# A change to a kernel

A Trainium2 kernel in Tile. Each change is traced through the code before it is run; then its result is given, and at the end why.

## The inputs

From the reference program:

~~~python
D_MODEL = 1024
BATCH = 1
SEQ = 256
DEPTH = 2
GRID_W = 64
CTX_LEN = 256
N_MIXERS = 2
EPS = 1e-6
NA_HEADS = 16
NA_HEAD_DIM = D_MODEL // NA_HEADS
WIN_H = 8
WIN_W = 16
HG_HEADS = 8
HG_EXPAND = 128
HG_FDIM = HG_HEADS * HG_EXPAND
HG_HEAD_V = D_MODEL // HG_HEADS
CHUNK = 64
D_FF = -(-(8 * D_MODEL) // (3 * 256)) * 256
N_NA_LAYERS = (DEPTH + 1) // 2
N_HG_LAYERS = DEPTH // 2
kernel_name = 'hybrid_na_hgrn2_dit_block'
_drawn_inputs = setup_inputs
def setup_inputs(seed: int = 0) -> dict:
    key = jax.random.key(seed)
    ks = jax.random.split(key, 20)
    f32 = jnp.float32
    def w(k, shape, fan_in):
        return jax.random.normal(k, shape, f32) * fan_in ** -0.5
    def gain(k, shape):
        return 1.0 + 0.02 * jax.random.normal(k, shape, f32)
    return {
        'x': jax.random.normal(ks[0], (BATCH, SEQ, D_MODEL), f32),
        'c': jax.random.normal(ks[1], (BATCH, D_MODEL), f32),
        'ctx': jax.random.normal(ks[2], (BATCH, CTX_LEN, D_MODEL), f32),
        'c_ctx': jax.random.normal(ks[3], (D_MODEL,), f32),
        'ada_w': w(ks[4], (DEPTH, D_MODEL, 6 * D_MODEL), D_MODEL),
        'ada_b': 0.02 * jax.random.normal(ks[5], (DEPTH, 6 * D_MODEL), f32),
        'norm1_g': gain(ks[6], (DEPTH, D_MODEL)),
        'norm2_g': gain(ks[7], (DEPTH, D_MODEL)),
        'na_w_qkv': w(ks[8], (N_NA_LAYERS, D_MODEL, 3 * D_MODEL), D_MODEL),
        'na_w_o': w(ks[9], (N_NA_LAYERS, D_MODEL, D_MODEL), D_MODEL),
        'na_q_gain': gain(ks[10], (N_NA_LAYERS, NA_HEAD_DIM)),
        'na_k_gain': gain(ks[11], (N_NA_LAYERS, NA_HEAD_DIM)),
        'na_rpb': 0.2 * jax.random.normal(ks[12], (N_NA_LAYERS, NA_HEADS, 2 * WIN_H - 1, 2 * WIN_W - 1), f32),
        'hg_w_in': w(ks[13], (N_HG_LAYERS, D_MODEL, 3 * HG_FDIM + 2 * D_MODEL), D_MODEL),
        'hg_lower': 0.5 * jax.random.normal(ks[14], (DEPTH, 2, HG_FDIM), f32),
        'hg_norm_g': gain(ks[15], (N_HG_LAYERS, HG_HEAD_V)),
        'hg_w_o': w(ks[16], (N_HG_LAYERS, D_MODEL, D_MODEL), D_MODEL),
        'ffn_w_in': w(ks[17], (DEPTH, D_MODEL, 2 * D_FF), D_MODEL),
        'ffn_w_out': w(ks[18], (DEPTH, D_FF, D_MODEL), D_FF),
    }
def setup_inputs(seed=0):
    import zlib
    import numpy as np
    out = dict(_drawn_inputs(seed))
    spreads = {}
    factors = {'norm1_g': 6.269,
     'norm2_g': 2.964,
     'na_q_gain': 8.0,
     'na_k_gain': 8.0,
     'na_rpb': 7.759,
     'hg_lower': 5.12,
     'hg_norm_g': 7.36}
    for name, (base, spread) in spreads.items():
        noise = np.random.default_rng([zlib.crc32(name.encode()), seed]).standard_normal(out[name].shape)
        drawn = base * np.exp(spread * noise) if base else spread * noise
        out[name] = jnp.asarray(drawn.astype(out[name].dtype))
    for name, factor in factors.items():
        out[name] = (out[name] * factor).astype(out[name].dtype)
    return out
~~~

## The kernel

This version passes the check below. Parts that the changes do not touch are left out, as marked.

~~~python
from contextlib import ExitStack
import concourse.bass as bass
import concourse.tile as tile
from concourse import mybir
from concourse.masks import make_identity
from concourse._compat import with_exitstack
F32 = mybir.dt.float32
F32R = mybir.dt.float32r
I32 = mybir.dt.int32
U8 = mybir.dt.uint8
AF = mybir.ActivationFunctionType
ALU = mybir.AluOpType
AX = mybir.AxisListType
P = 128
T = 512
D = 1024
KT = D // P
DFF = 2816
NFF = DFF // P
NH = 16
DH = 64
HG = 8
EPS = 1e-6
NEG = -1e30
MAGIC = float(0x5F3759DF)
LAT = slice(0, 256)
CTX = slice(256, 512)
HALVES = ((0, LAT), (1, CTX))
FFN_ADA = ((0, 5), (1, 1), (1, 0), (1, 2), (1, 4), (1, 3))
def cap(ap, off, dims):
    return bass.AP(ap.tensor, ap.offset + off, [list(ap.ap[0])] + [list(d) for d in dims])
class Block:
    def __init__(self, ctx, tc, ins, out):
        self.ctx, self.tc, self.nc, self.out = ctx, tc, tc.nc, out
        for k, v in ins.items():
            setattr(self, "in_" + k, v)
        self.const = self.pool(ctx, "const", 1)
        self.wpool = self.pool(ctx, "wpool", 2)
        self.apool = self.pool(ctx, "apool", 2)
        self.spool = self.pool(ctx, "spool", 2)
        self.psum = ctx.enter_context(tc.tile_pool(name="psum", bufs=2, space=bass.MemoryType.PSUM))
    def pool(self, ctx, name, bufs):
        return ctx.enter_context(self.tc.tile_pool(name=name, bufs=bufs, reuse_waits="tile"))
    def bank(self, tag="mm"):
        return self.psum.tile([P, T], F32, tag=tag, name=tag, bufs=3 if tag == "mm" else 2)
    def mm(self):
        return self.bank("mm")
    def mixed(self):
        self.turn = (getattr(self, "turn", -1) + 1) % 7
        return self.bank(("mm", "ax0", "ax1", "mm", "ax0", "ax1", "mm")[self.turn])
    def setup(self):
        nc, const = self.nc, self.const
        self.eps = const.tile([P, 1], F32, name="eps")
        nc.vector.memset(self.eps, EPS)
        warm = self.spool.tile([P, 1], F32, name="warm", tag="warm")
        nc.scalar.activation(warm, self.eps, AF.Sigmoid)
        self.ident = const.tile([P, P], F32, name="ident")
        make_identity(nc, self.ident)
        self.ones = const.tile([P, P], F32, name="ones")
        nc.gpsimd.memset(self.ones, 1.0)
        self.cs = const.tile([P, KT, 32], F32, name="cs")
        nc.gpsimd.memset(self.cs, 0.0)
        self.pick = const.tile([P, 2, 32], F32, name="pick")
# ... lines 64 to 66 left out
        with ExitStack() as ctx:
            ip = self.pool(ctx, "init", 1)
            crow = ip.tile([16, P], F32, name="crow")
            nc.scalar.dma_start(crow[0:8], self.in_c.rearrange("b (j p) -> (b j) p", p=P))
            nc.scalar.dma_start(crow[8:16], self.in_c_ctx.rearrange("(j p) -> j p", p=P))
            xt = ip.tile([P, 4, D], F32, name="xt")
# ... lines 73 to 75 left out
            rows = ip.tile([P, 2, P], F32, name="rows")
# ... lines 77 to 85 left out
            ss = ip.tile([P, 4], F32, name="ss")
            junk = ip.tile([P, D], mybir.dt.bfloat16, name="junk")
# ... lines 88 to 96 left out
            self.cols = const.tile([P, 2, P], F32, name="cols")
# ... lines 98 to 106 left out
            self.q_gain = const.tile([P, 1], F32, name="q_gain")
            nc.vector.tensor_scalar_mul(self.q_gain, c1[:, 33:34], -(DH**-0.5))
            self.k_gain = c1[:, 34:35]
            self.omlb = const.tile([P, 16], F32, name="omlb")
            self.nomlb = const.tile([P, 16], F32, name="nomlb")
# ... lines 112 to 114 left out
            self.mod = [const.tile([P, 6, KT, 2], F32, name=f"mod{l}") for l in range(2)]
            self.gs = [const.tile([P, 2, KT, 2], F32, name=f"gs{l}") for l in range(2)]
            self.x = [const.tile([P, T], F32, name=f"x{k}") for k in range(KT)]
            self.hh = [const.tile([P, T], F32R, name=f"hh{k}") for k in range(KT)]
            self.hl = [const.tile([P, T], F32R, name=f"hl{k}") for k in range(KT)]
            for k in range(KT):
                if k == 4:
                    yb = self.mixed()
                    for tt in range(4):
                        t = slice(tt * P, (tt + 1) * P)
                        dg = ip.tile([P, P], F32, name="dg")
                        nc.vector.tensor_scalar_mul(dg, self.ident, y[:, tt : tt + 1])
                        nc.tensor.matmul(yb[:, t], self.ones, dg, start=True, stop=True, skip_group_check=True)
                    y0 = ip.tile([P, T], F32, name="y0")
# ... lines 129 to 135 left out
            for i in range(3):
                pool, bufs = (self.wpool, 2) if i < 2 else (ip, 1)
                ws.append(
                    [pool.tile([P, KT, 256], dt, name=n, tag=n, bufs=bufs)
# ... lines 140 to 143 left out
            for qd in range(4):
# ... lines 145 to 154 left out
                if qd < 3:
                    self.ada_first(ip, qd + 1)
                for (raw, wh, wl), banks in zip(ws, self.early):
                    for tt in range(4):
                        i = tt % 2
                        self.toks(
                            banks[tt // 2][:, i * 256 : (i + 1) * 256], (wh, wl), tt, (2 * qd, 2 * qd + 1),
                            qd == 0 and i == 0, qd == 3 and i == 1,
                        )
    def masks(self):
        nc, const = self.nc, self.const
        self.lv = const.tile([P, 6, 32], U8, name="lv")
        with ExitStack() as ctx:
            mp = self.pool(ctx, "mp", 2)
            a = mp.tile([P, 32], I32, name="mka")
            b = mp.tile([P, 32], I32, name="mkb")
            nc.gpsimd.iota(a, pattern=[[1, 32]], base=0, channel_multiplier=0)
            nc.gpsimd.iota(b, pattern=[[0, 32]], base=0, channel_multiplier=1)
            nc.vector.tensor_scalar(b, b, 31, None, op0=ALU.bitwise_and)
            nc.vector.tensor_tensor(a, a, b, op=ALU.bitwise_xor)
            for lg in range(5):
                c = mp.tile([P, 32], I32, name="mkc")
                nc.vector.tensor_scalar(c, a, lg, None, op0=ALU.logical_shift_right)
                nc.vector.tensor_scalar(self.lv[:, lg], c, 1, None, op0=ALU.is_equal)
            nc.vector.tensor_scalar(self.lv[:, 5], a, 0, None, op0=ALU.is_equal)
    def ada_rows(self, tiles, cs=None):
        nc = self.nc
        cs = self.cs if cs is None else cs
        last = len(tiles) - 1 if isinstance(tiles, list) else KT - 1
        ps = self.psum.tile([P, T], F32, tag="ada", name="ada_ps", bufs=1)
        for k, w in enumerate(tiles):
            for j in range(4):
                nc.tensor.matmul(
# ... lines 188 to 195 left out
        row = self.spool.tile([P, 256], F32, name="ada_row", tag="ada_row", bufs=1)
        nc.vector.tensor_copy(row, ps[:, 0:256])
        for b in range(2):
            nc.tensor.transpose(ps[:, 256 + b * P : 256 + (b + 1) * P], row[:, b * P : (b + 1) * P], self.ident)
        return ps[:, 256:512]
    def ada_put(self, l, m, k0, nj, cols, j0):
        nc = self.nc
        mod = self.mod[l][:, m, k0 : k0 + 2 * nj]
        bias = self.ada_b[l][:, m * KT + k0 : m * KT + k0 + 2 * nj]
        nc.vector.tensor_tensor(
            mod.rearrange("p (j b) s -> p j b s", b=2),
            cap(cols, 32 * j0, [[32, nj], [P, 2], [1, 2]]),
            cap(bias, 0, [[2, nj], [1, 2], [0, 2]]),
            op=ALU.add,
        )
        if m in (1, 4):
            g = self.n1g[l] if m == 1 else self.n2g[l]
            nc.vector.scalar_tensor_tensor(
                self.gs[l][:, m // 4, k0 : k0 + 2 * nj],
                mod,
                1.0,
                cap(g, k0, [[1, 2 * nj], [0, 2]]),
                op0=ALU.add,
                op1=ALU.mult,
            )
    def ada_first(self, ip, qd):
        nc = self.nc
        ps = self.psum.tile([P, T], F32, tag="ada", name="ada_ps", bufs=1)
        for k in range(KT):
            w = ip.tile([P, 2, 256], F32, name="ada_first", bufs=18)
# ... lines 226 to 241 left out
        row = self.spool.tile([P, 256], F32, name="ada_row", tag="ada_row", bufs=1)[:, 0:P]
        nc.vector.tensor_copy(row, ps[:, 0:P])
        nc.tensor.transpose(ps[:, 256 : 256 + P], row, self.ident)
        for m in (1, 0):
            mod = self.mod[0][:, m, 2 * qd : 2 * qd + 2]
            nc.vector.tensor_tensor(
                mod,
                cap(ps[:, :], 256 + 64 * m, [[32, 2], [1, 2]]),
                cap(self.ada_b[0], m * KT + 2 * qd, [[1, 2], [0, 2]]),
                op=ALU.add,
            )
        nc.vector.scalar_tensor_tensor(
            self.gs[0][:, 0, 2 * qd : 2 * qd + 2], self.mod[0][:, 1, 2 * qd : 2 * qd + 2], 1.0,
            cap(self.n1g[0], 2 * qd, [[1, 2], [0, 2]]), op0=ALU.add, op1=ALU.mult,
        )
    def ada(self, l, params, pool=None):
        nc = self.nc
        for m in params:
            def tiles():
                for k in range(KT):
                    w = (pool or self.apool).tile([P, D], F32, name="ada_raw", tag="ada_raw")
                    nc.sync.dma_start(w, self.in_ada_w[l, k * P : (k + 1) * P, m * D : (m + 1) * D])
                    yield w
            self.ada_put(l, m, 0, 4, self.ada_rows(tiles()), 0)
    def ada_steps(self, l, params):
        nc = self.nc
        def pair(m, k):
            ws = []
            for e in range(2):
                w = self.apool.tile([P, D], F32, name="ada_raw", tag="ada_raw")
                nc.sync.dma_start(w, self.in_ada_w[l, (k + e) * P : (k + e + 1) * P, m * D : (m + 1) * D])
                ws.append(w)
            return ws
        todo = [(m, k) for m in params for k in range(0, KT, 2)]
        ws, turn = pair(*todo[0]), None
        yield
        for n, (m, k) in enumerate(todo):
            if k == 0:
                ps = self.psum.tile([P, T], F32, tag="ada", name="ada_ps", bufs=1)
            for e, w in enumerate(ws):
                for j in range(4):
                    nc.tensor.matmul(
                        ps[32 * j : 32 * j + 32, 0:256], self.cs[:, k + e, :], w[:, j * 256 : (j + 1) * 256],
                        start=(k + e == 0), stop=(k + e == KT - 1), tile_position=(0, 32 * j), skip_group_check=True,
                    )
            if n < len(todo) - 1:
                ws = pair(*todo[n + 1])
            if k == KT - 2:
                row = self.spool.tile([P, 256], F32, name="ada_row", tag="ada_row", bufs=1)
                nc.vector.tensor_copy(row, ps[:, 0:256])
                yield
                for b in range(2):
                    nc.tensor.transpose(ps[:, 256 + b * P : 256 + (b + 1) * P], row[:, b * P : (b + 1) * P], self.ident)
                self.ada_put(l, m, 0, 4, ps[:, 256:512], 0)
            else:
                yield
    def ada_aside(self, params, pool, eng=None):
        nc = self.nc
        eng = eng or nc.vector
        for l, m in params:
            ns = 1 if l == 1 and m > 1 else 2
            acc = [pool.tile([P, D], F32, name=f"ada_acc{s}", tag=f"ada_acc{s}", bufs=1) for s in range(ns)]
            for k in range(KT):
                w = self.apool.tile([P, D], F32, name="ada_raw", tag="ada_raw")
                nc.sync.dma_start(w, self.in_ada_w[l, k * P : (k + 1) * P, m * D : (m + 1) * D])
                for s in range(ns):
                    c = self.cs[:, k, s : s + 1]
                    if k == 0:
                        eng.tensor_scalar_mul(acc[s], w, c)
                    else:
                        eng.scalar_tensor_tensor(acc[s], w, c, acc[s], op0=ALU.mult, op1=ALU.add)
                if k < KT - 1:
                    yield
            self.ada_put(l, m, 0, 4, self.ada_rows(acc, self.pick), 0)
            yield
    def norm_begin(self):
        self.acc = self.spool.tile([P, T], F32, name="acc", tag="acc", bufs=1)
    def norm_add(self, k, r):
        nc = self.nc
        if k == 0:
            nc.scalar.square(self.acc[:, r], self.x[k][:, r])
            if r.start == 0:
                warm = self.spool.tile([P, 1], F32, name="warm", tag="warm")
                nc.scalar.activation(warm, self.acc[:, 0:1], AF.Abs_reciprocal_sqrt, bias=self.eps, scale=1.0)
            return
        sq = self.spool.tile([P, 256], F32, name="sq", tag="sq")
        nc.scalar.square(sq, self.x[k][:, r])
        if k < KT - 1:
            nc.vector.tensor_tensor(self.acc[:, r], self.acc[:, r], sq, op=ALU.add)
        else:
            self.sq_last = sq
    def norm_end(self, l, which, s, r):
        nc = self.nc
        ps = self.mixed()[:, 0:256]
        nc.tensor.matmul(ps, self.ones, self.acc[:, r], start=True, stop=False)
        nc.tensor.matmul(ps, self.ones, self.sq_last, start=False, stop=True)
        y = self.spool.tile([P, 256], F32, name="rs_y", tag="rs_y")
        z = self.spool.tile([P, 256], F32, name="rs_z", tag="rs_z", bufs=1)
        nc.scalar.activation(y, ps, AF.Abs_reciprocal_sqrt, bias=self.eps, scale=1.0 / D)
# ... lines 341 to 343 left out
        for k in range(KT):
            self.modulate(l, which, k, s, r, y)
    def modulate(self, l, which, k, s, r, y):
        nc = self.nc
        t = self.spool.tile([P, 256], F32, name="ht", tag="ht")
        sh = self.mod[l][:, 3 * which, k, s : s + 1]
        nc.vector.scalar_tensor_tensor(
            t, self.x[k][:, r], self.gs[l][:, which, k, s : s + 1], y, op0=ALU.mult, op1=ALU.mult
        )
        nc.scalar.activation(self.hh[k][:, r], t, AF.Identity, bias=sh, scale=1.0)
        nc.vector.scalar_tensor_tensor(
            self.hl[k][:, r], t, sh, self.hh[k].bitcast(F32)[:, r], op0=ALU.add, op1=ALU.subtract
        )
    def weights_in_ctx(self, ap):
        nc = self.nc
        raw = self.wpool.tile([P, KT, 256], F32, name="w_raw", tag="w_raw")
        nc.sync.dma_start(raw, ap.rearrange("(k p) c -> p k c", p=P))
        for k in range(KT):
            nc.scalar.copy(self.hh[k][:, CTX], raw[:, k])
            nc.vector.tensor_tensor(
                self.hl[k][:, CTX], raw[:, k], self.hh[k].bitcast(F32)[:, CTX], op=ALU.subtract
            )
        return [t[:, CTX] for t in self.hh], [t[:, CTX] for t in self.hl]
    def weights(self, ap, pieces=4, pool=None):
        nc = self.nc
        nk = ap.shape[0] // P
        raw = self.wpool.tile([P, KT, 256], F32, name="w_raw", tag="w_raw")[:, 0:nk]
        wh, wl = [
            pool.tile([P, nk, 256], F32R, name=n + "_own", tag=n + "_own")
            if pool
            else self.wpool.tile([P, KT, 256], F32R, name=n, tag=n)
            for n in ("w_hi", "w_lo")
        ]
        nc.sync.dma_start(raw, ap.rearrange("(k p) c -> p k c", p=P))
        cuts = [nk * i // pieces for i in range(pieces + 1)]
        for a, b in zip(cuts[:-1], cuts[1:]):
            self.split(wh, wl, raw, slice(a, b))
        return wh, wl
    def split(self, wh, wl, raw, ks):
        self.nc.scalar.copy(wh[:, ks], raw[:, ks])
        self.nc.vector.tensor_tensor(wl[:, ks], raw[:, ks], wh.bitcast(F32)[:, ks], op=ALU.subtract)
    def prod(self, out, pairs, start=True, stop=True):
        n = len(pairs)
        for i, ((lh, ll), (rh, rl)) in enumerate(pairs):
            for j, (a, b) in enumerate(((lh, rh), (lh, rl), (ll, rh))):
                self.nc.tensor.matmul(
                    out,
                    a,
                    b,
                    start=(start and i == 0 and j == 0),
                    stop=(stop and i == n - 1 and j == 2),
                    skip_group_check=True,
                )
    def feat(self, out, w, m, r):
        wh, wl = w
        c = slice(m * P, (m + 1) * P)
        self.prod(out, [((wh[:, k, c], wl[:, k, c]), (self.hh[k][:, r], self.hl[k][:, r])) for k in range(KT)])
    def toks(self, out, w, tt, ks=range(KT), start=True, stop=True):
        wh, wl = w
        t = slice(tt * P, (tt + 1) * P)
        self.prod(out, [((self.hh[k][:, t], self.hl[k][:, t]), (wh[:, k], wl[:, k])) for k in ks], start, stop)
    def rsqrt(self, u):
        nc = self.nc
        n = u.shape[1]
        y = self.spool.tile([P, n], F32, name=f"rq_y{n}", tag=f"rq_y{n}")
        b = self.spool.tile([P, n], F32, name=f"rq_b{n}", tag=f"rq_b{n}")
        nc.vector.tensor_scalar(y.bitcast(I32), u.bitcast(I32), -0.5, MAGIC, op0=ALU.mult, op1=ALU.add)
        for _ in range(3):
            nc.vector.tensor_tensor(b, y, y, op=ALU.mult)
            nc.vector.scalar_tensor_tensor(b, b, -0.5, u, op0=ALU.mult, op1=ALU.mult)
            nc.vector.scalar_tensor_tensor(y, b, 1.5, y, op0=ALU.add, op1=ALU.mult)
        return y
    def residual(self, l, which, m, s, r, ps):
        g = self.mod[l][:, 2 + 3 * which, m, s : s + 1]
        self.nc.vector.scalar_tensor_tensor(
            self.x[m][:, r], ps, g, self.x[m][:, r], op0=ALU.mult, op1=ALU.add
        )
    def in_order(self, first):
        ins = [i for i in self.nc.cur_bb.bb.instructions[first:] if i.engine == mybir.EngineType.PE]
        for i, j in zip(ins[:-1], ins[1:]):
            self.tc.add_manual_dep(
                j, i.name, mybir.DependencyInfo(mybir.DependencyClass.NoSync, mybir.DependencyReason.DATA),
                reason="in_order",
            )
    def na(self):
        nc = self.nc
        ctx = ExitStack()
        np_ = self.pool(ctx, "na", 2)
        oh = [np_.tile([P, T], F32R, name=f"oh{k}", bufs=1) for k in range(KT)]
        ol = [np_.tile([P, T], F32R, name=f"ol{k}", bufs=1) for k in range(KT)]
        self.ql = [self.spool.tile([P, T], F32R, name="ql0", tag="acc", bufs=1), np_.tile([P, T], F32R, name="ql1", bufs=1)]
        for a in range(2):
            nc.gpsimd.memset(self.ql[a][64 - 64 * a : 128 - 64 * a].bitcast(F32), 0.0)
        wq = self.in_na_w_qkv[0]
        first = len(nc.cur_bb.bb.instructions)
        banks = {(0, i, b): self.early[i][b] for i in range(3) for b in range(2)}
        done = {}
        blocks = [(g, i) for g in range(1, 4) for i in (2, 0, 1)]
        loaded = {}
        def load(n):
            if n < len(blocks):
                g, i = blocks[n]
                loaded[n] = self.weights(wq[:, i * D + g * 256 : i * D + (g + 1) * 256])
        def pieces():
            load(0)
            for n, (g, i) in enumerate(blocks):
                for tt in range(4):
                    if tt % 2 == 0:
                        banks[g, i, tt // 2] = self.mm()
                    self.toks(banks[g, i, tt // 2][:, tt % 2 * 256 : tt % 2 * 256 + 256], loaded[n], tt)
                    if tt == 0:
                        load(n + 1)
                    yield
            yield from self.ada_steps(0, (2, 4, 3))
        steps = pieces()
        def fill(n):
            for _ in range(n):
                next(steps, None)
        def normed(g, i, b):
            if b == 0:
                done[g, i] = np_.tile([P, 4, 256], F32, name=f"qk_{i}", tag=f"qk_{i}", bufs=1)
            ps = banks[g, i, b]
            sq = np_.tile([P, 8, DH], F32, name="qk_sq", tag="qk_sq", bufs=1)
            pv = ps.rearrange("p (h d) -> p h d", d=DH)
            nc.scalar.square(sq, pv)
            ss = np_.tile([P, 8], F32, name="qk_ss", tag="qk_ss")
            nc.vector.reduce_sum(ss, sq, axis=AX.X)
            nc.vector.tensor_scalar(ss, ss, 1.0 / DH, EPS, op0=ALU.mult, op1=ALU.add)
            y = self.rsqrt(ss)
            nc.vector.tensor_tensor(
                done[g, i][:, 2 * b : 2 * b + 2].rearrange("p i (h d) -> p (i h) d", d=DH),
                pv,
                cap(y[:, :], 0, [[1, 8], [0, DH]]),
                op=ALU.mult,
            )
        def values(g, b):
            if b == 0:
                done[g, 2] = np_.tile([P, 4, 256], F32, name="v", tag="v")
            nc.scalar.copy(done[g, 2][:, 2 * b : 2 * b + 2].rearrange("p i c -> p (i c)"), banks[g, 2, b])
        for i in range(2):
            for b in range(2):
                normed(0, i, b)
        for b in range(2):
            values(0, b)
        fill(2)
        pair = [self.na_pair(np_, pr, done, oh, ol) for pr in range(2 * 4)]
        next(pair[0])
        values(1, 0)
        fill(2)
        values(1, 1)
        for g in range(4):
            one, two = pair[2 * g : 2 * g + 2]
            next(one)
            fill(2)
            next(one)
            fill(2)
            next(two)
            next(one)
            if g < 3:
                for b in range(2):
                    normed(g + 1, 0, b)
            fill(1)
            next(one, None)
            fill(1)
            if g < 3:
                normed(g + 1, 1, 0)
            next(two)
            fill(2)
            if g < 3:
                normed(g + 1, 1, 1)
            next(two)
            fill(1)
            if g < 3:
                next(pair[2 * g + 2])
            next(two)
            fill(1)
            next(two, None)
            if g < 2:
                values(g + 2, 0)
            fill(2)
            if g < 2:
                values(g + 2, 1)
        assert next(steps, steps) is steps
        self.in_order(first)
        self.norm_begin()
        for mc in range(4):
            w = self.weights(self.in_na_w_o[0][:, mc * 256 : (mc + 1) * 256])
            ps = [self.mm() for _ in range(2)]
            for rs in ((slice(0, T),),) if mc < 3 else ((LAT,), (CTX,)):
                for r in rs:
                    for m in range(2):
                        cc = slice(m * P, (m + 1) * P)
                        self.prod(
                            ps[m][:, r],
                            [((w[0][:, k, cc], w[1][:, k, cc]), (oh[k][:, r], ol[k][:, r])) for k in range(KT)],
                        )
                        for s, h in HALVES:
                            if r.start <= h.start < r.stop:
                                self.residual(0, 0, 2 * mc + m, s, h, ps[m][:, h])
                                self.norm_add(2 * mc + m, h)
                    if r.stop == 256 or r.start == 256:
                        self.norm_end(0, 1, r.start // 256, r)
        ctx.close()
    def na_pair(self, np_, pr, done, oh, ol):
        nc = self.nc
        g, j = pr // 2, pr % 2
        qn, v = [done[g, i] for i in range(2)], done[g, 2]
        tb = np_.tile([P, 12 * 64 + 256], F32, name="tb", tag="tb")
        tv = tb[:, 0:768].rearrange("p (a w) -> p a w", w=64)
        nc.gpsimd.memset(tb[:, 768:1024], 0.0)
        rpb = self.in_na_rpb
        for u in range(2):
            q = slice(64 * u, 64 * u + 64)
            for a in range(2):
                off = (2 * pr + a) * 465 + (4 + u) * 31 - 48
# ... lines 559 to 562 left out
        for u in range(2):
            q = slice(64 * u, 64 * u + 64)
            nc.gpsimd.affine_select(
                out=tv[q, :, 0:48], in_=tv[q, :, 0:48], pattern=[[0, 12], [1, 48]], base=8 - 63,
                channel_multiplier=1, compare_op=ALU.is_ge, fill=-NEG,
            )
            nc.gpsimd.affine_select(
                out=tv[q, :, 16:64], in_=tv[q, :, 16:64], pattern=[[0, 12], [-1, 48]], base=63 + 7 - 16,
                channel_multiplier=-1, compare_op=ALU.is_ge, fill=-NEG,
            )
        tps = [self.bank(f"ax{which}") for which in range(2)]
        for which in range(2):
            for tt in range(4):
                nc.tensor.transpose(
                    tps[which][:, tt * P : (tt + 1) * P], qn[which][:, tt, j * P : (j + 1) * P], self.ident
                )
        back = [[P, 4], [-1, P]]
        qs, ks = [], []
        for a in range(2):
            own, other = slice(64 * a, 64 * a + 64), slice(64 - 64 * a, 128 - 64 * a)
            qa = np_.tile([P, T], F32R, name=f"qs{a}", tag=f"qs{a}", bufs=1)
            ka = np_.tile([P, T], F32R, name=f"ks{a}", tag=f"ks{a}", bufs=1)
# ... lines 585 to 589 left out
            for half in (own, other):
                nc.scalar.activation(cap(qa[half], P - 1, back), src, AF.Copy, scale=self.q_gain[own])
            nc.vector.scalar_tensor_tensor(
                cap(self.ql[a][own], P - 1, back), src, self.q_gain[own], cap(qa.bitcast(F32)[own], P - 1, back),
                op0=ALU.mult, op1=ALU.subtract,
            )
            qs.append(qa)
            ks.append(ka)
        yield
        def scores(ps, a, q, kr):
            t = slice(q * P, (q + 1) * P)
            nc.tensor.matmul(ps, qs[a][:, t], ks[a][:, kr], start=True, stop=False, skip_group_check=True)
            nc.tensor.matmul(ps, self.ql[a][:, t], ks[a][:, kr], start=False, stop=True, skip_group_check=True)
        def softmax(src, p, neg, a):
            l = np_.tile([P, 1], F32, name="sm_l", tag=f"sm_l{a}")
            nc.scalar.activation(p, src, AF.Exp, bias=neg, scale=-1.0, accum_out=l)
            nc.vector.reciprocal(l, l)
            nc.vector.tensor_scalar_mul(p, p, l)
        pl = [np_.tile([P, 4, 256], F32, name="pt_l", tag=f"pt_l{a}", bufs=1) for a in range(2)]
        pc = [np_.tile([P, 2, 256], F32, name="pt_c", tag=f"pt_c{a}", bufs=1) for a in range(2)]
        both = [(i, a) for i in range(2) for a in range(2)]
        sbs, ms = {}, {}
        for i, a in both:
            ps = self.bank(f"ax{a}")
            scores(ps, a, i, slice(0, T))
            sb = np_.tile([P, T], F32, name="sb", tag=f"sb{a}")
            m = np_.tile([P, 1], F32, name="sm_m", tag=f"sm_m{a}")
            st = a * 384 + (2 - 2 * i) * 64
            nc.vector.tensor_tensor_reduce(
                out=sb.rearrange("p (a b) -> p a b", a=2),
                in0=ps.rearrange("p (a b) -> p a b", a=2),
                in1=cap(tb[:, :], st, [[768 - st, 2], [1, 256]]),
                op0=ALU.add, op1=ALU.min, scale=1.0, scalar=3e38, accum_out=m,
            )
            sbs[i, a], ms[i, a] = sb, m
        for i, a in both:
            softmax(sbs[i, a], sbs[i, a], ms[i, a], a)
        yield
        for i, a in both:
            tp = self.bank(f"ax{a}")
            for kt in range(4):
                nc.tensor.transpose(tp[:, kt * P : (kt + 1) * P], sbs[i, a][:, kt * P : (kt + 1) * P], self.ident)
            dst = cap(pl[a][:, 0], i * P + P - 1, [[256, 4], [-1, P]])
            src = tp.rearrange("p (k q) -> p k q", q=P)
            if i == 0:
                nc.scalar.copy(dst, src)
            else:
                nc.vector.tensor_copy(dst, src)
        sbc = []
        for a in range(2):
# ... lines 640 to 642 left out
            sb = np_.tile([P, 2, 256], F32, name="sbc", tag=f"sb{a}")
            m = np_.tile([P, 2], F32, name="sm_mc", tag=f"sm_mc{a}")
            nc.vector.tensor_reduce(m, ps.rearrange("p (i k) -> p i k", i=2), axis=AX.X, op=ALU.min)
            for i in range(2):
                softmax(ps[:, i * 256 : (i + 1) * 256], sb[:, i], m[:, i : i + 1], a)
            sbc.append(sb)
        yield
        for a in range(2):
            tp = self.bank(f"ax{a}")
# ... lines 652 to 656 left out
            nc.scalar.copy(
                cap(pc[a][:, 0], P - 1, [[256, 2], [P, 2], [-1, P]]), tp.rearrange("p (k i q) -> p k i q", k=2, i=2)
            )
        yield
        o = self.bank("ax0")
        for part, n, k0 in ((pl, 4, 0), (pc, 2, 2)):
            q = slice(128 * k0, 128 * k0 + 256)
            for kt in range(n):
                for a in range(2):
# ... lines 666 to 670 left out
                    )
        nc.scalar.copy(oh[pr], o)
        nc.vector.tensor_tensor(ol[pr], o, oh[pr].bitcast(F32), op=ALU.subtract)
    def ffn(self, l, r, splits, mid_bufs, after=None, aside=None):
        nc = self.nc
        ctx = ExitStack()
        fp = self.pool(ctx, f"ffn{l}", 2)
        steps = aside(fp) if aside else iter(())
        n = r.stop - r.start
        halves = [h for h in HALVES if h[1].start < r.stop]
        wi, wo = self.in_ffn_w_in[l], self.in_ffn_w_out[l]
        f0 = 0
        for si, nff in enumerate(splits):
            mid = []
            for fc in range(f0, f0 + nff, 2):
                pieces = 8 if fc == 0 else 4
                wa = self.weights(wi[:, fc * P : fc * P + 256], pieces)
                wu = self.weights(wi[:, DFF + fc * P : DFF + fc * P + 256], pieces)
                banks = [(self.mixed()[:, 0:n], self.mixed()[:, 0:n]) for _ in range(2)]
                for h in [h for _, h in halves] if fc == 0 and n == T else [r]:
                    for m in range(2):
                        self.feat(banks[m][0][:, h], wa, m, h)
                        self.feat(banks[m][1][:, h], wu, m, h)
                for m in range(2):
                    pa, pu = banks[m]
                    sa = fp.tile([P, n], F32, name="sa", tag="sa")
                    nc.scalar.activation(sa, pa, AF.Silu)
                    nc.vector.tensor_tensor(sa, sa, pu, op=ALU.mult)
                    mh = fp.tile([P, n], F32R, name="mid_h", tag="mid_h", bufs=mid_bufs)
                    ml = fp.tile([P, n], F32R, name="mid_l", tag="mid_l", bufs=mid_bufs)
                    nc.scalar.copy(mh, sa)
                    nc.vector.tensor_tensor(ml, sa, mh.bitcast(F32), op=ALU.subtract)
                    mid.append((mh, ml))
                for _ in range(3):
                    next(steps, None)
            last = si == len(splits) - 1
            for mc in range(4):
                ps = [self.mixed()[:, 0:n] for _ in range(2)]
                nb = -(-nff // KT)
                cuts = [nff * i // nb for i in range(nb + 1)]
                blocks = list(zip(cuts[:-1], cuts[1:]))
                def block(k0, k1, pool=None):
                    return self.weights(
                        wo[(f0 + k0) * P : (f0 + k1) * P, mc * 256 : (mc + 1) * 256], pool=pool
                    )
                def part(k0, k1, w, m, c):
                    cc = slice(m * P, (m + 1) * P)
                    self.prod(
                        ps[m][:, c],
                        [((w[0][:, i - k0, cc], w[1][:, i - k0, cc]), (mid[i][0][:, c], mid[i][1][:, c]))
                         for i in range(k0, k1)],
                        start=(k0 == 0), stop=(k1 == nff),
                    )
                if last and mc == 3 and n == T:
                    ws = [block(*b, fp) for b in blocks]
                    for s, c in halves:
                        for m in range(2):
                            for b, w in zip(blocks, ws):
                                part(*b, w, m, c)
                            self.residual(l, 1, 2 * mc + m, s, c, ps[m][:, c])
                            after(2 * mc + m, s, c)
                else:
                    for b in blocks:
                        w = block(*b)
                        for m in range(2):
                            part(*b, w, m, slice(0, n))
                    for m in range(2):
                        for s, c in halves:
                            self.residual(l, 1, 2 * mc + m, s, c, ps[m][:, c])
                            if last:
                                after(2 * mc + m, s, c)
                for _ in range(2):
                    next(steps, None)
            f0 += nff
        assert next(steps, steps) is steps
        ctx.close()
    def hgrn(self):
        nc = self.nc
        self.masks()
        yctx, ctx = ExitStack(), ExitStack()
        yp = self.pool(yctx, "hy", 1)
        gp = self.pool(ctx, "hg", 2)
        self.zeros = gp.tile([P, 256], F32, name="zeros", bufs=1)
        nc.gpsimd.memset(self.zeros, 0.0)
        yh = [yp.tile([P, 256], F32R, name=f"yh{k}") for k in range(HG)]
        yl = [yp.tile([P, 256], F32R, name=f"yl{k}") for k in range(HG)]
        wi = self.in_hg_w_in[0]
        for hp in range(4):
            def wblock(i):
                return self.weights(wi[:, i * D + hp * 256 : i * D + (hp + 1) * 256])
            f = [[None, None], [None, None]]
            for d in range(2):
                w = wblock(3 + d)
                banks = [self.mm() for _ in range(2)]
                for r in (LAT, CTX) if hp == 0 and d == 0 else (slice(0, T),):
                    for m in range(2):
                        self.feat(banks[m][:, r], w, m, r)
                for m in range(2):
                    sg = gp.tile([P, T], F32, name=f"sg{d}", tag=f"sg{d}")
                    nc.scalar.activation(sg, banks[m], AF.Sigmoid, scale=-1.0)
                    f[m][d] = sg
            def project(i):
                w = wblock(i)
                if i == 1:
                    v = gp.tile([P, 4, 256], F32, name="hv", tag="hv")
                    for b in range(2):
                        ps = self.mm()
                        for j in range(2):
                            self.toks(ps[:, j * 256 : (j + 1) * 256], w, 2 * b + j)
                        nc.scalar.copy(v[:, 2 * b : 2 * b + 2].rearrange("p i c -> p (i c)"), ps)
                    return v
                ps = self.mm()
                for m in range(2):
                    self.feat(ps[:, m * 256 : (m + 1) * 256], w, m, LAT)
                t = gp.tile([P, T], F32, name=f"qg{i}", tag=f"qg{i}")
# ... lines 786 to 795 left out
            for m in range(2):
# ... lines 797 to 800 left out
                yy = gp.tile([P, 256], F32, name="yy", tag="yy")
# ... lines 802 to 810 left out
        for mc in range(4):
# ... lines 812 to 819 left out
            def part(k, m, start, stop):
                cc = slice(m * P, (m + 1) * P)
                self.prod(banks[m], [((wh[k][:, cc], wl[k][:, cc]), (yh[k], yl[k]))], start, stop)
# ... lines 823 to 836 left out
    def hgrn_head(self, gp, h, m, sg, v, q):
        nc = self.nc
        xq = gp.tile([P, 4, 256], F32, name="xq", tag="xq")
        kc = gp.tile([P, 2, 256], F32, name="kc", tag="kc")
        fl = gp.tile([P, 2, T], F32, name="fl", tag="fl")
# ... lines 842 to 846 left out
        ks = gp.tile([P, 256], F32, name="ks", tag="ks")
# ... lines 848 to 851 left out
        wt = gp.tile([P, 2, 256], F32, name="wt", tag="wt")
# ... lines 853 to 868 left out
        kt = gp.tile([P, 4, P], F32, name="kt", tag="kt")
# ... lines 870 to 878 left out
        st = gp.tile([P, 2, P], F32, name="st", tag="st")
        nc.scalar.copy(st.rearrange("p d c -> p (d c)"), sp[:, 0:256])
        yield None
        dc = gp.tile([P, 2, 32], F32, name="dc", tag="dc")
        x0 = xq[:, 0]
        def within(lvb, lhs, rhs):
            for i in range(2):
                for j in range(4):
                    n = 4 * i + j
                    nc.tensor.matmul(
                        lvb[32 * j : 32 * j + 32, i * 32 : (i + 1) * 32], lhs[:, 32 * n : 32 * n + 32], rhs(n),
                        start=True, stop=True, tile_position=(0, 32 * j), skip_group_check=True,
                    )
        def merge(mk, lvb):
            nc.vector.copy_predicated(
                out=dc,
                mask=self.lv[:, mk : mk + 1, :].broadcast_to([P, 2, 32]),
                data=lvb.rearrange("p (a b) -> p a b", a=2),
            )
# ... lines 898 to 905 left out
        for lg in range(7):
# ... lines 907 to 909 left out
            if lg < 6:
                km = gp.tile([P, 256], F32, name="km", tag=f"km{m}", bufs=1)
# ... lines 912 to 940 left out
            nt = gp.tile([P, 2, 2 * nb], F32, name=f"tot{lg}", tag=f"tot{lg}")
# ... lines 942 to 948 left out
        at = gp.tile([P, 2, 256], F32, name="at", tag="at")
# ... lines 950 to 961 left out
        ss = gp.tile([P, 2], F32, name="o_ss", tag="o_ss")
        sq = gp.tile([P, 2, P], F32, name="o_sq", tag="o_sq", bufs=1)
# ... lines 964 to 968 left out
        else:
            y = gp.tile([P, 2], F32, name="o_y", tag="o_y")
            b = gp.tile([P, 2], F32, name="o_b", tag="o_b")
# ... lines 972 to 975 left out
        on = gp.tile([P, 256], F32, name="on", tag="on")
# ... lines 977 to 979 left out
    def finish(self, ctx):
        nc = self.nc
        op = self.pool(ctx, "outp", 2)
        self.osb = [op.tile([P, 2, T], F32, name="osb", tag="osb") for _ in range(2)]
# ... lines 984 to 998 left out
    def run(self):
        nc = self.nc
        self.setup()
        self.na_and_ada()
    def na_and_ada(self):
        self.na()
        def after(mt, s, c):
            if mt == 0 and s == 0:
                self.norm_begin()
            self.norm_add(mt, c)
            if mt == KT - 1:
                self.norm_end(1, 0, s, c)
        self.ffn(0, slice(0, T), (12, 10), 14, after, lambda pool: self.ada_aside(FFN_ADA, pool))
        self.hgrn()
        with ExitStack() as ctx:
            self.ffn(1, LAT, (NFF,), NFF, self.finish(ctx))
_NAMES = ['x', 'c', 'ctx', 'c_ctx', 'ada_w', 'ada_b', 'norm1_g', 'norm2_g', 'na_w_qkv', 'na_w_o', 'na_q_gain',
          'na_k_gain', 'na_rpb', 'hg_w_in', 'hg_lower', 'hg_norm_g', 'hg_w_o', 'ffn_w_in', 'ffn_w_out']
@with_exitstack
def hybrid_block_kernel(ctx: ExitStack, tc: tile.TileContext, *args):
    Block(ctx, tc, dict(zip(_NAMES, args[:-1])), args[-1]).run()
_INS = _NAMES
_OUTS = [((1, 256, 1024), 'float32')]
def kernel(**inputs):
# ... lines 1023 to 1029 left out
    for name in _INS:
# ... lines 1031 to 1034 left out
        args.append(nc.dram_tensor(f"in_{name}_dram", a.shape, _mybir.dt.from_np(a.dtype), kind="ExternalInput").ap())
    for i, (shape, dtype) in enumerate(_OUTS):
        dt = _mybir.dt.from_np(_np.dtype(dtype))
        args.append(nc.dram_tensor(f"out_{i}_dram", shape, dt, kind="ExternalOutput").ap())
# ... lines 1039 to 1044 left out
~~~

## The check

Each version is built for the chip and then run in the instruction-level simulator with its race detector on. The run must end, and the outputs must be finite and agree with the reference within bounds. A version can fail by a data race, a semaphore race, a deadlock, NaN or inf, wrong values, a read of memory that it has not written, or a refusal by the build. The simulator fills memory that was never written with NaN and refuses most reads of bytes that still belong to an earlier tile. Tile gives a tile its slot at its first write; tiles of one tag take their slots in the order in which the code first writes them, while other ready work may be reordered; a deadlock over slots is found when the kernel is built. The race detector takes semaphore waits and drains, with what follows from them, as order. Queue order serves between TensorE's matmuls and transposes, except in the row-tile case below; on another engine it does not order a compute instruction's write after an earlier compute instruction's read, whatever the distance. It also counts as data races, when nothing orders them, two engines on one PSUM bank and 32-partition quadrant, reads included; two matmuls from different row tiles of one tiling mode into one bank and quadrant; and two Pool instructions in which different Q7 cores both read or both write the same 16 partitions, the cores being counted from each operand's start partition. A wait on an engine's compute instruction covers its earlier compute instructions. Most reads of SBUF or PSUM bytes last written under another tensor's name are refused, padding included.

## Change 1, to the kernel above

~~~diff
--- before.py
+++ after.py
@@ -402,11 +402,15 @@
         wh, wl = w
         t = slice(tt * P, (tt + 1) * P)
         self.prod(out, [((self.hh[k][:, t], self.hl[k][:, t]), (wh[:, k], wl[:, k])) for k in ks], start, stop)
-    def rsqrt(self, u):
+    def rsqrt(self, u, pool=None):
         nc = self.nc
         n = u.shape[1]
-        y = self.spool.tile([P, n], F32, name=f"rq_y{n}", tag=f"rq_y{n}")
-        b = self.spool.tile([P, n], F32, name=f"rq_b{n}", tag=f"rq_b{n}")
+        y, b = [
+            pool.tile([P, 32], F32, name=f"rq_{x}", tag=f"rq_{x}", bufs=1)[:, 0:n]
+            if pool
+            else self.spool.tile([P, n], F32, name=f"rq_{x}{n}", tag=f"rq_{x}{n}")
+            for x in "yb"
+        ]
         nc.vector.tensor_scalar(y.bitcast(I32), u.bitcast(I32), -0.5, MAGIC, op0=ALU.mult, op1=ALU.add)
         for _ in range(3):
             nc.vector.tensor_tensor(b, y, y, op=ALU.mult)
@@ -444,6 +448,16 @@
             if n < len(blocks):
                 g, i = blocks[n]
                 loaded[n] = self.weights(wq[:, i * D + g * 256 : i * D + (g + 1) * 256])
+        outs = {}
+        def wo_weights(mc):
+            return self.weights(self.in_na_w_o[0][:, mc * 256 : (mc + 1) * 256])
+        def out_sums(mc, m, r, ks):
+            w, cc = outs[mc][0], slice(m * P, (m + 1) * P)
+            self.prod(
+                outs[mc][1 + m][:, r],
+                [((w[0][:, k, cc], w[1][:, k, cc]), (oh[k][:, r], ol[k][:, r])) for k in ks],
+                ks[0] == 0, ks[-1] == KT - 1,
+            )
         def pieces():
             load(0)
             for n, (g, i) in enumerate(blocks):
@@ -454,89 +468,111 @@
                     if tt == 0:
                         load(n + 1)
                     yield
-            yield from self.ada_steps(0, (2, 4, 3))
+            for mc, m in ((0, 0), (0, 1), (1, 0)):
+                if m == 0:
+                    outs[mc] = [wo_weights(mc)]
+                outs[mc].append(self.mm())
+                for ks in (range(3), range(3, 6)):
+                    out_sums(mc, m, slice(0, T), ks)
+                    yield
         steps = pieces()
         def fill(n):
             for _ in range(n):
                 next(steps, None)
-        def normed(g, i, b):
-            if b == 0:
-                done[g, i] = np_.tile([P, 4, 256], F32, name=f"qk_{i}", tag=f"qk_{i}", bufs=1)
-            ps = banks[g, i, b]
-            sq = np_.tile([P, 8, DH], F32, name="qk_sq", tag="qk_sq", bufs=1)
-            pv = ps.rearrange("p (h d) -> p h d", d=DH)
-            nc.scalar.square(sq, pv)
-            ss = np_.tile([P, 8], F32, name="qk_ss", tag="qk_ss")
-            nc.vector.reduce_sum(ss, sq, axis=AX.X)
+        def normed(g, which):
+            todo = [(i, b) for i in which for b in range(2)]
+            n = 8 * len(todo)
+            ss = np_.tile([P, 32], F32, name="qk_ss", tag="qk_ss", bufs=1)[:, 0:n]
+            for e, (i, b) in enumerate(todo):
+                if b == 0:
+                    done[g, i] = np_.tile([P, 4, 256], F32, name=f"qk_{i}", tag=f"qk_{i}", bufs=1)
+                sq = np_.tile([P, 8, DH], F32, name="qk_sq", tag="qk_sq", bufs=1)
+                nc.scalar.square(sq, banks[g, i, b].rearrange("p (h d) -> p h d", d=DH))
+                nc.vector.reduce_sum(ss[:, 8 * e : 8 * e + 8], sq, axis=AX.X)
             nc.vector.tensor_scalar(ss, ss, 1.0 / DH, EPS, op0=ALU.mult, op1=ALU.add)
-            y = self.rsqrt(ss)
-            nc.vector.tensor_tensor(
-                done[g, i][:, 2 * b : 2 * b + 2].rearrange("p i (h d) -> p (i h) d", d=DH),
-                pv,
-                cap(y[:, :], 0, [[1, 8], [0, DH]]),
-                op=ALU.mult,
-            )
+            y = self.rsqrt(ss, np_)
+            for e, (i, b) in enumerate(todo):
+                nc.vector.tensor_tensor(
+                    done[g, i][:, 2 * b : 2 * b + 2].rearrange("p i (h d) -> p (i h) d", d=DH),
+                    banks[g, i, b].rearrange("p (h d) -> p h d", d=DH),
+                    cap(y[:, :], 8 * e, [[1, 8], [0, DH]]),
+                    op=ALU.mult,
+                )
         def values(g, b):
             if b == 0:
                 done[g, 2] = np_.tile([P, 4, 256], F32, name="v", tag="v")
             nc.scalar.copy(done[g, 2][:, 2 * b : 2 * b + 2].rearrange("p i c -> p (i c)"), banks[g, 2, b])
-        for i in range(2):
-            for b in range(2):
-                normed(0, i, b)
+        normed(0, (0, 1))
         for b in range(2):
             values(0, b)
-        fill(2)
+        fill(3)
         pair = [self.na_pair(np_, pr, done, oh, ol) for pr in range(2 * 4)]
         next(pair[0])
-        values(1, 0)
-        fill(2)
-        values(1, 1)
+        fill(1)
+        for b in range(2):
+            values(1, b)
+        fill(1)
+        aside = self.ada_steps(0, (2, 4, 3))
         for g in range(4):
             one, two = pair[2 * g : 2 * g + 2]
             next(one)
             fill(2)
+            if g in (1, 3):
+                next(aside)
             next(one)
-            fill(2)
+            fill(2 if 0 < g < 3 else 1)
+            if g == 3:
+                next(aside)
             next(two)
             next(one)
             if g < 3:
-                for b in range(2):
-                    normed(g + 1, 0, b)
-            fill(1)
+                normed(g + 1, (0,))
+                fill(1)
+            if g in (1, 3):
+                next(aside)
             next(one, None)
             fill(1)
-            if g < 3:
-                normed(g + 1, 1, 0)
             next(two)
             fill(2)
+            if g in (1, 3):
+                next(aside)
             if g < 3:
-                normed(g + 1, 1, 1)
+                normed(g + 1, (1,))
             next(two)
-            fill(1)
+            if g < 2:
+                fill(1)
+            if g > 0:
+                next(aside)
+            next(two)
+            if g < 2:
+                fill(1)
+            if g == 2:
+                next(aside)
             if g < 3:
                 next(pair[2 * g + 2])
-            next(two)
-            fill(1)
             next(two, None)
             if g < 2:
-                values(g + 2, 0)
-            fill(2)
-            if g < 2:
-                values(g + 2, 1)
+                fill(2)
+                for b in range(2):
+                    values(g + 2, b)
+            if g == 2:
+                next(aside)
+            if g == 0:
+                next(aside)
         assert next(steps, steps) is steps
+        assert next(aside, aside) is aside
         self.in_order(first)
         self.norm_begin()
         for mc in range(4):
-            w = self.weights(self.in_na_w_o[0][:, mc * 256 : (mc + 1) * 256])
-            ps = [self.mm() for _ in range(2)]
+            if mc > 1:
+                outs[mc] = [wo_weights(mc), self.mm(), self.mm()]
+            elif mc == 1:
+                outs[mc].append(self.mm())
+            ps = outs[mc][1:]
             for rs in ((slice(0, T),),) if mc < 3 else ((LAT,), (CTX,)):
                 for r in rs:
                     for m in range(2):
-                        cc = slice(m * P, (m + 1) * P)
-                        self.prod(
-                            ps[m][:, r],
-                            [((w[0][:, k, cc], w[1][:, k, cc]), (oh[k][:, r], ol[k][:, r])) for k in range(KT)],
-                        )
+                        out_sums(mc, m, r, range(6 if 2 * mc + m < 3 else 0, KT))
                         for s, h in HALVES:
                             if r.start <= h.start < r.stop:
                                 self.residual(0, 0, 2 * mc + m, s, h, ps[m][:, h])
~~~

### Trace

1. The diff, hunk by hunk.
- `rsqrt` gains `pool`. With a pool, `y` and `b` become 32-column tiles `rq_y`, `rq_b` with `bufs=1`, cut to `[:, 0:n]`.
- `outs`, `wo_weights` and `out_sums` are new. They touch tags `w_raw`/`w_hi`/`w_lo`, `mm` banks and `oh`/`ol`.
- `pieces()` ends in six partial output-projection steps in place of `ada_steps`.
- `normed` takes a tuple of indices and batches them over one `qk_ss` of 32 columns, `bufs=1`.
- The schedule of `fill`, `next(pair)` and `values` is rewritten, and `aside = self.ada_steps(0, (2, 4, 3))` is stepped by hand.
- The closing projection loop reuses `outs` and completes the partial sums.

2. Generator counts. `pieces` yields 9 × 4 = 36 times for blocks and 3 × 2 = 6 for projections, 42 in all. Fills: 3+1+1 = 5 before the loop; g=0: 2+1+1+1+2+1+1+2 = 11; g=1: 2+2+1+1+2+1+1+2 = 12; g=2: 2+2+1+1+2 = 8; g=3: 2+1+1+2 = 6. The sum is 42, so `assert next(steps, steps) is steps` meets an ended generator.

`ada_steps` yields once up front and once for each of 12 pairs, 13 in all. `next(aside)` runs once at g=0, 4 times at g=1, 3 at g=2 and 5 at g=3: 13. The assert's own `next` then runs the last transposes and `ada_put` for m=3, ahead of `self.in_order(first)`. No bare `next` raises StopIteration.

`na_pair` has four yields and so needs five calls. `one` gets its first as `pair[2*g+2]` (or before the loop), then four more; `two` gets four `next(two)` and `next(two, None)`. Both finish inside their g.

3. `mm` slots: three banks, and PE order is pinned by `in_order`. Can a new bank wait on a reader that itself needs a later matmul? Number the piece steps k=1..42; banks open at odd k.
- Start: all early banks are read by `normed(0, (0, 1))` and `values(0, b)` before k=1. k=1..4 fill B1 and B2; `values(1, b)` reads both; k=5 opens B3.
- g=0: k=6..8 complete B3 and B4, then `normed(1, (0,))` reads them. k=9..12 complete B5 and B6, where B6 reuses B3's slot, already read; `normed(1, (1,))` follows. k=13..16 complete B7 and B8 before `values(2, b)`.
- g=1: k=17..20 complete B9 and B10 before `normed(2, (0,))`; k=24 ends B12 before `normed(2, (1,))`; k=28 ends B14 before `values(3, b)`.
- g=2: k=29..32, then `normed(3, (0,))`; k=33..36, then `normed(3, (1,))`.
- g=3: k=37, 39 and 41 open O1, O2, O3, replacing B16, B17, B18, all read.

Every bank is complete when its reader is written, and each replaced bank's readers precede the new write. No cycle appears.

4. Closing loop. mc=0 finishes O1 and O2 and their residuals. mc=1 appends O4, which needs O1. mc=2 takes O5 and O6, needing O2 and O3; mc=3 takes O7 and O8, needing O4 and O5. Each predecessor's `residual` is already written. Weights: `outs[0]` and `outs[1]` fill both slots of `w_hi`/`w_lo`; `loaded[8]` was last read at k=36, before `wo_weights(1)` at k=41; `wo_weights(2)` follows mc=0's last use. This closes.

5. Do the split sums add up? `out_sums` passes `ks[0] == 0, ks[-1] == KT - 1`. For (0,0), (0,1) and (1,0): range(3) starts; range(3, 6) neither starts nor stops; `range(6 if 2 * mc + m < 3 else 0, KT)` is 6..7, which only stops. The Trainium skill's PSUM page says a start clears bits over its own bank and written quadrants; O1..O3 hold separate banks, and the ada matmuls start in the `ada` bank. The partial sums survive. At mc=3 each half runs all eight k, the CTX start clearing bits after LAT is complete.

6. Are `oh[0..5]` written before k=37? `oh[5]` and `ol[5]` come from pair 5's last stage, `next(two, None)` at g=2; k=37 is in g=3. `out_sums` reads `oh[6]` and `oh[7]` only in the closing loop. All reads follow their writes.

7. Moved `next(pair[2 * g + 2])`: it now follows `two`'s fourth stage. `qs`/`ks` have `bufs=1`; the printed second stage reads them and the left-out lines of the third stage may. Both precede the rewrite. `tps` are read in the first stage itself, so `ax0` is free for `o`. The new pair reads `done[g+1, 0..2]`, all written by then.

`qk_0`, `qk_1` with `bufs=1`: `normed(g + 1, (0,))` follows `two`'s first stage, which holds the old tiles' transposes. `v` with two slots: `values(g + 2)` comes after `next(two, None)`, the last reader of group g.

8. New `normed`/`rsqrt`. With n=32 or 16, `reduce_sum` fills `ss[:, 8*e : 8*e+8]` for every e, covering 0..n before `tensor_scalar` reads. The scalar op writes all of `y`, and `b` is written before it is read. `cap(y[:, :], 8 * e, ...)` starts from the slice's offset and partition step, and e ≤ 3 stays within 32 columns. `.bitcast` on a slice already occurs in `self.ql[a][64 - 64 * a : 128 - 64 * a].bitcast(F32)`. Each `tensor_tensor` of `normed` takes one PSUM input and one from SBUF, legal for VectorE. `qk_sq`, bufs=1, is released by its `reduce_sum` before the next square. No unwritten byte is read.

9. Ada rows. Next weights are fetched after the matmuls that read the current two `ada_raw` tiles. The single `ada` bank is reopened after the previous `ada_put`. `mod[0]` index 2 is written before `residual`; 4 and 3 before `norm_end`.

10. SBUF is near full, so bytes per partition.
- const: 49152 for x/hh/hl plus about 4736 small = 53888.
- wpool 49152; apool 8192.
- spool: 64+1024+2048+2048+2048+1024+2048 = 10304.
- na: oh/ol 32768, ql1 2048, qk 8192, sq 2048, v 8192, tb 8192, qs/ks 8192, pt_l 8192, pt_c 4096, sb 8192, sm tiles 384 = 90496.

That is 212032. Old small tiles add 64 (`qk_ss`) and 128 (`rq_y8`, `rq_b8`): 212224. The new ones add 128 + 256: 212416. The SBUF page's roughly 208 KiB is about 212,800. The printed tiles fit by about 400 bytes with growth of 192; left-out tiles cannot be counted.

11. Weighing. Counts, slots, start flags and data order all close. The riskiest new access is the long-open accumulation in three `mm` banks, closed by `range(6 if 2 * mc + m < 3 else 0, KT)` and by B16..B18 being read before k=37. The residual risk is the thin SBUF margin. The forecast is that the version passes.

Verdict before the run: it passes the check (chance of passing: 87 in 100).

### Result

The version passed the check. It also gave the right result on a Trainium2 chip.

## Why change 1 passed

A near version read memory that it had not written, or went out of bounds:

~~~text
RuntimeError: Attempt to read data for sbuf tensor oh5_868 (id: 122) accessed memory that's potentially conflicting with
  - xt_93 (line 72, id: 13)
~~~

From that version to this one:

~~~diff
--- before.py
+++ after.py
@@ -517,10 +517,11 @@
             one, two = pair[2 * g : 2 * g + 2]
             next(one)
-            fill(1)
-            if g > 0:
+            fill(2)
+            if g in (1, 3):
                 next(aside)
-            fill(1)
             next(one)
             fill(2 if 0 < g < 3 else 1)
+            if g == 3:
+                next(aside)
             next(two)
             next(one)
@@ -528,28 +529,33 @@
                 normed(g + 1, (0,))
                 fill(1)
-            if g > 0:
+            if g in (1, 3):
                 next(aside)
             next(one, None)
             fill(1)
             next(two)
-            fill(1)
-            if g > 0:
+            fill(2)
+            if g in (1, 3):
                 next(aside)
-            fill(1)
             if g < 3:
                 normed(g + 1, (1,))
             next(two)
-            fill(1)
+            if g < 2:
+                fill(1)
             if g > 0:
                 next(aside)
             next(two)
-            fill(1)
+            if g < 2:
+                fill(1)
+            if g == 2:
+                next(aside)
             if g < 3:
                 next(pair[2 * g + 2])
             next(two, None)
-            fill(2)
             if g < 2:
+                fill(2)
                 for b in range(2):
                     values(g + 2, b)
+            if g == 2:
+                next(aside)
             if g == 0:
                 next(aside)
~~~

The delicate place is where the partial projection sums begin. `out_sums` reads `oh[k]`/`ol[k]`, and the second piece of each sum, `range(3, 6)`, needs `oh[5]`, which pair 5 writes only in its last stage, at `next(two, None)` of g=2.

The passing version spends 5 fills before the loop, 11 at g=0, 12 at g=1 and 8 at g=2: 36, exactly the block steps. Steps 37 and 38 therefore run in the first `fill(2)` of g=3, after `oh[5]` exists. The lines that keep step 38 behind that write are the two `if g < 2:` guards on `fill(1)`. The `fill(2)` moved under `if g < 2:` follows `next(two, None)` in any case; it only puts both steps off to g=3.

The near version had none of these three guards, so g=2 made 12 fills. Step 36 fell at the second of the two `fill(1)` calls after the second `next(two)`, step 37 after the third, and step 38 after the fourth, still ahead of `next(two, None)`. Step 38 read `oh5` before its first write; the message names `oh5_868`, on bytes last belonging to `xt_93`.

The rule comes from the check's text and the message: most reads of bytes that still belong to an earlier tile are refused, this matmul's among them. Tile orders a read behind writes already traced; here the write came later in the code.

The trace in hindsight. The forecast was right. Step 6 decided it, resting on the fill counts of step 2: 5+11+12+8 = 36 before g=3, then 6, making 42; the aside count 1+4+3+5 = 13 also recounts. Step 11 ranked the held `mm` banks as riskiest, while the near run shows that the timing of `oh[5]` was; step 6 had already closed that.

Step 7 leaned partly on left-out lines of `na_pair` (the definition of `src` behind "read in the first stage itself", and the third stage's scores). Step 10 could not count the left-out tiles; its printed sum of 212416 recounts, and the result settles that the build found space. The pass also settles the bank and slot doubts.

To carry over. When a hand-stepped generator of filler work gains steps that read another generator's outputs, count the fills up to each such step and check that the last producer stage it reads has already been traced.
